# A change to a kernel

A Trainium2 kernel in Tile for eight cores. Each change is traced through the code before it is run; then its result is given, and at the end why.

## The inputs

From the reference program:

~~~python
D_MODEL = 1024
BATCH = 1
SEQ = 1024
DEPTH = 1
GRID_W = 64
CTX_LEN = 256
DA_HEADS = 4
DA_HEAD_DIM = 64
DA_V_DIM = 2 * DA_HEAD_DIM
DA_WIDTH = DA_HEADS * DA_V_DIM
HG_HEADS = 4
HG_HEAD_DIM = 128
HG_WIDTH = HG_HEADS * HG_HEAD_DIM
MIX_WIDTH = DA_WIDTH + HG_WIDTH
IN_WIDTH = 3 * DA_WIDTH + 5 * HG_WIDTH
SPLITS = (DA_WIDTH, 2 * DA_WIDTH, 3 * DA_WIDTH, 3 * DA_WIDTH + HG_WIDTH,
          3 * DA_WIDTH + 2 * HG_WIDTH, 3 * DA_WIDTH + 3 * HG_WIDTH, 3 * DA_WIDTH + 4 * HG_WIDTH)
CTX_KV_END = 3 * DA_WIDTH + 3 * HG_WIDTH
CTX_SPLITS = (DA_WIDTH, 2 * DA_WIDTH, 2 * DA_WIDTH + HG_WIDTH, 2 * DA_WIDTH + 2 * HG_WIDTH)
CHUNK = 64
Q_BLOCK = 128
N_EXPERTS = 16
CAPACITY_FACTOR = 2
EXPERT_FF = 1024
ROPE_THETA = 10000.0
NORM_EPS = 1e-6
kernel_name = "hybrid_diffattn_hgrn2_ecmoe_dit_layer"
_drawn_inputs = setup_float32
def setup_float32(seed: int = 0) -> dict:
    key = jax.random.key(0)
    ks = jax.random.split(key, 24)
    D = D_MODEL
    def nrm(k, shape, scale):
        return jax.random.normal(k, shape, jnp.float32) * scale
    return {
        "x": nrm(ks[0], (BATCH, SEQ, D), 1.0),
        "c": nrm(ks[1], (BATCH, D), 1.0),
        "ctx": nrm(ks[2], (BATCH, CTX_LEN, D), 1.0),
        "c_ctx": nrm(ks[3], (D,), 1.0),
        "w_ada": nrm(ks[4], (DEPTH, D, 6 * D), 0.5 * D ** -0.5),
        "b_ada": nrm(ks[5], (DEPTH, 6 * D), 0.02),
        "norm_pre_mix": 1.0 + nrm(ks[6], (DEPTH, D), 0.05),
        "norm_post_mix": 1.0 + nrm(ks[7], (DEPTH, D), 0.05),
        "norm_pre_ffn": 1.0 + nrm(ks[8], (DEPTH, D), 0.05),
        "norm_post_ffn": 1.0 + nrm(ks[9], (DEPTH, D), 0.05),
        "w_in": nrm(ks[10], (DEPTH, D, IN_WIDTH), D ** -0.5),
        "da_lambda_q1": nrm(ks[11], (DEPTH, DA_HEAD_DIM), 0.1),
        "da_lambda_k1": nrm(ks[12], (DEPTH, DA_HEAD_DIM), 0.1),
        "da_lambda_q2": nrm(ks[13], (DEPTH, DA_HEAD_DIM), 0.1),
        "da_lambda_k2": nrm(ks[14], (DEPTH, DA_HEAD_DIM), 0.1),
        "da_subln": 1.0 + nrm(ks[15], (DEPTH, DA_V_DIM), 0.05),
        "hg_lower_bound": nrm(ks[16], (DEPTH + 1, 2, HG_WIDTH), 0.5),
        "hg_norm": 1.0 + nrm(ks[17], (DEPTH, HG_HEAD_DIM), 0.05),
        "w_out": nrm(ks[18], (DEPTH, MIX_WIDTH, D), MIX_WIDTH ** -0.5),
        "w_router": nrm(ks[19], (DEPTH, D, N_EXPERTS), D ** -0.5),
        "w_gate": nrm(ks[20], (DEPTH, N_EXPERTS, D, EXPERT_FF), D ** -0.5),
        "w_up": nrm(ks[21], (DEPTH, N_EXPERTS, D, EXPERT_FF), D ** -0.5),
        "w_down": nrm(ks[22], (DEPTH, N_EXPERTS, EXPERT_FF, D), EXPERT_FF ** -0.5),
    }
def setup_float32(seed=0):
    import zlib
    import numpy as np
    out = dict(_drawn_inputs(seed))
    spreads = {}
    factors = {'norm_post_ffn': 3.816,
     'da_lambda_k1': 2.731,
     'da_lambda_q2': 3.598,
     'da_lambda_k2': 4.412,
     'da_subln': 2.896}
    for name, (base, spread) in spreads.items():
        noise = np.random.default_rng([zlib.crc32(name.encode()), seed]).standard_normal(out[name].shape)
        drawn = base * np.exp(spread * noise) if base else spread * noise
        out[name] = jnp.asarray(drawn.astype(out[name].dtype))
    for name, factor in factors.items():
        out[name] = (out[name] * factor).astype(out[name].dtype)
    return out
def setup_inputs():
    return {k: jnp.asarray(v).astype(jnp.bfloat16) for k, v in setup_float32(0).items()}
~~~

## The kernel

This version passes the check below. Parts that the changes do not touch are left out, as marked.

~~~python
import numpy as np
import ml_dtypes
from concourse import mybir
import concourse.bass as bass
from concourse.kernels.custom_comms.mesh import (
    tile_mesh_allgather_device,
    tile_mesh_alltoall_device,
)
dt = mybir.dt
Alu = mybir.AluOpType
AF = mybir.ActivationFunctionType
AX = mybir.AxisListType
F16, F32, BF = dt.float16, dt.float32, dt.bfloat16
RG = [list(range(8))]
# ... lines 15 to 22 left out
def _tables():
# ... lines 24 to 29 left out
    sgn = np.concatenate([-np.ones(16), np.ones(16), -np.ones(16), np.ones(16)])
    sin = sin * sgn[None]
    cs = np.stack([np.concatenate([cos, cos], 1).T, np.concatenate([sin, sin], 1).T], 1)
    rope = cs.astype(np.float16)
    c4 = cs.reshape(128, 2, 8, 2, 64)
    ropeq = np.stack([c4[:, :, :, d].reshape(128, 2, 512) for d in range(2)]).astype(np.float16)
    ident = np.eye(128)
# ... lines 37 to 47 left out
def kernel(tc, ins, outs):
    nc = tc.nc
    V, A, G, T = nc.vector, nc.scalar, nc.gpsimd, nc.tensor
    pid = nc.partition_id()
    hd = pid // 2
    dr = pid % 2
# ... lines 54 to 62 left out
    with ExitStack() as st:
        P = st.enter_context(tc.sbuf_pool(name="persist", bufs=1))
        W = st.enter_context(tc.sbuf_pool(name="wts", bufs=1, side="right"))
        phP = ExitStack()
        PS = phP.enter_context(tc.psum_pool(name="ps", bufs=2))
        def big(name, dtype=F32):
            n = 1536 if dtype == F32 else 3072
            return PS.tile([128, n], dtype, name=name, tag="big")
        def small(name, dtype=F32):
            n = 512 if dtype == F32 else 1024
            return PS.tile([128, n], dtype, name=name, tag="s")
# ... lines 74 to 81 left out
        id32 = P.tile([128, 128], F32, name="id32")
        idb = P.tile([128, 128], BF, name="idb")
        sgn = P.tile([128, 4], F32, name="sgn")
# ... lines 85 to 87 left out
        cols = P.tile([128, 84], F32, name="cols")
        ident, perm, tri, iot = (c16[:, i * 128 : (i + 1) * 128] for i in range(4))
# ... lines 90 to 97 left out
        phI = ExitStack()
# ... lines 99 to 104 left out
        xown = P.tile([128, 1024], BF, name="xown")
# ... lines 106 to 124 left out
        win = {}
        late = []
        def winload(n, off):
            win[n] = A0.tile([128, 8, 128], BF, name="w_" + n)
# ... lines 129 to 135 left out
        wr = P.tile([128, 8, 16], BF, name="wr")
        nc.sync.dma_start(out=wr[:], in_=ins["w_router"][0].rearrange("(k p) x -> p k x", p=128))
        def sigmoid_chain(dst, src, scale=-1.0):
            A.activation(dst, src, AF.Exp, scale=scale)
            V.tensor_scalar(out=dst, in0=dst, scalar1=1e18, scalar2=None, op0=Alu.min)
            A.activation(dst, dst, AF.Ln, bias=1.0)
            A.activation(dst, dst, AF.Exp, scale=-1.0)
        csg = X0.tile([128, 2], F32, name="csg")
        cs16 = A0.tile([128, 2], F16, name="cs16")
        sigmoid_chain(csg[:], cin[:])
        V.tensor_tensor(out=cs16[:], in0=csg[:], in1=cin[:], op=Alu.mult)
# ... lines 147 to 158 left out
        V.tensor_scalar(out=xro[:], in0=xown[:], scalar1=rx[:, 0:1], scalar2=None, op0=Alu.mult)
        V.tensor_scalar(out=xco[:], in0=xcown[:], scalar1=rx[0:32, 1:2], scalar2=None, op0=Alu.mult)
# ... lines 161 to 184 left out
        V.tensor_copy(out=cols[:], in_=pc[:, 0:84])
# ... lines 186 to 190 left out
        V.tensor_scalar(out=b1[:], in0=cols[:, 40:48], scalar1=1.0, scalar2=None, op0=Alu.add)
# ... lines 192 to 194 left out
        V.tensor_reduce(out=mA[:].rearrange("p a b -> p (a b)"), in_=recv32[0][:, :, 320:352].rearrange("p r x -> p x r"), axis=AX.X, op=Alu.add)
        bcc = lambda a: a.unsqueeze(1).to_broadcast([128, 2, 8])
        V.tensor_tensor(out=gs1[:], in0=mA[:, 8:16, :].rearrange("p k c -> p c k"), in1=bcc(b1[:]), op=Alu.add)
        V.tensor_tensor(out=gs1[:], in0=gs1[:], in1=bcc(cols[:, 0:8]), op=Alu.mult)
        V.tensor_tensor(out=sh1[:], in0=mA[:, 0:8, :].rearrange("p k c -> p c k"), in1=bcc(cols[:, 32:40]), op=Alu.add)
        hT = A0.tile([128, 8, 1280], F16, name="hT")
        ev = None
        for k in range(8):
            src = recv[k // 4][:, :, (k % 4) * 160 : (k % 4) * 160 + 160]
            dst = hT[:, k, 256:1280].rearrange("p (r t) -> p r t", t=128)
            V.tensor_scalar(
                out=hT[:, k, 0:256].rearrange("p (r t) -> p r t", t=32), in0=src[:, :, 128:160], scalar1=gs1[:, 1, k : k + 1],
                scalar2=sh1[:, 1, k : k + 1], op0=Alu.mult, op1=Alu.add,
            )
            if k % 2 == 0:
                i_ = V.tensor_scalar(
                    out=dst, in0=src[:, :, 0:128], scalar1=gs1[:, 0, k : k + 1], scalar2=sh1[:, 0, k : k + 1], op0=Alu.mult, op1=Alu.add,
                )
                ev, last_h = ev or i_, i_
            else:
                A.activation(dst, src[:, :, 0:128], AF.Identity, bias=sh1[:, 0, k : k + 1], scale=gs1[:, 0, k : k + 1])
        hTo = P.tile([128, 8, 128], F16, name="hTo")
        for k in range(8):
            G.tensor_scalar(
                out=hTo[:, k], in0=mine[k // 4][:, (k % 4) * 160 : (k % 4) * 160 + 128], scalar1=gs1[:, 0, k : k + 1], scalar2=sh1[:, 0, k : k + 1], op0=Alu.mult, op1=Alu.add,
            )
        late.append(winload("q", hd * 128))
        wvi = A0.tile([128, 8, 256], BF, name="wvi")
        late.append(nc.sync.dma_start(out=wvi[:, :, 0:128], in_=wv[:, :, bass.ds(hd * 128 + 1024, 128)]))
        late.append(nc.sync.dma_start(out=wvi[:, :, 128:256], in_=wv[:, :, bass.ds(hd * 128 + 2560, 128)]))
        rope = A0.tile([128, 2, 1024], F16, name="rope")
        late.append(nc.sync.dma_start(out=rope[:], in_=rope_d[:, :, :]))
        ropeq = A0.tile([128, 2, 512], F16, name="ropeq")
        late.append(nc.sync.dma_start(out=ropeq[:], in_=ropeq_d.rearrange("d p c t -> p d c t")[:, bass.ds(dr, 1)].rearrange("p d c t -> p (d c) t")))
        late.append(winload("hq", hd * 128 + 3072))
        wa2 = W.tile([128, 8192], BF, name="wa2", tag="w_gate0")
        late.append(nc.sync.dma_start(out=wa2[:, 0:4096], in_=ins["w_ada"][0, bass.ds(pid * 128, 128), 2048:6144]))
        wg_in = wa2[:, 4096:8192].rearrange("p (k x) -> p k x", k=8)
        late.append(nc.sync.dma_start(out=wg_in, in_=wv[:, :, 3584:4096]))
        def wload(pool, n, e_, tag=None):
            w_ = pool.tile([128, 8, 1024], BF, name=f"{n}{e_}", tag=tag or f"{n}{e_}")
            src = ins["w_out"][0] if n == "w_out" else ins[n][0, e_]
            src = src.rearrange("(k p) f -> p k f", p=128)
            for q_ in range(2):
                i_ = nc.sync.dma_start(out=w_[:, 4 * q_ : 4 * q_ + 4], in_=src[:, 4 * q_ : 4 * q_ + 4])
                late.append(i_)
            return w_
        wo = wload(W, "w_out", 0)
        for i_ in late:
            after(i_, ev)
        phX.close()
        SEG = ((0, 512), (512, 512), (1024, 256))
        H0 = phA.enter_context(tc.sbuf_pool(name="pH", bufs=1, reuse_waits="tile"))
        def mm(ps, w, lo, n, ks=range(8)):
            for k in ks:
                for o in range(0, n, 512):
                    w_ = min(512, n - o)
# ... lines 252 to 261 stand in the diff
        V.tensor_scalar(out=lbc[:, 0:1], in0=lbc[:, 0:1], scalar1=1e18, scalar2=1.0, op0=Alu.min, op1=Alu.add)
# ... lines 263 to 369 stand in the diff
                for i in range(4):
# ... lines 371 to 399 stand in the diff
        def S(i, sub):
            sps = aS[i, sub] = big("sps")
# ... lines 402 to 409 stand in the diff
            nm = aM[i, sub] = H0.tile([128, 1], F32, name="nm", tag="nm", bufs=3)
            V.tensor_scalar(out=nm[:], in0=mx[:], scalar1=-0.125, scalar2=None, op0=Alu.mult)
        def EX(i, sub):
            p16 = H0.tile([128, 1280], F16, name="p16", tag="p16", bufs=4)
            sm = H0.tile([128, 1], F32, name="sm", tag="sm", bufs=4)
            aP[i, sub] = p16, sm
            A.activation(p16[:], aS[i, sub][:, 0:1280], AF.Exp, bias=aM[i, sub][:, 0:1], scale=0.125, accum_out=sm[:])
        def SM(i, sub):
            sm = aP[i, sub][1]
            V.reciprocal(out=sm[:], in_=sm[:])
            if sub == 1:
                V.tensor_tensor(out=sm[:], in0=sm[:], in1=lam[:, 2:3], op=Alu.mult)
            d_ = aG[i, sub] = H0.tile([128, 128], F16, name="dg", tag="dg", bufs=4)
            V.tensor_scalar(out=d_[:], in0=ident, scalar1=sm[:, 0:1], scalar2=None, op0=Alu.mult)
        def AP(i, seg):
            if seg == 0:
                aT[i] = H0.tile([128, 1280], F16, name="aT", tag="aT", bufs=2)
            lo, n = SEG[seg]
            aps = small("aps")
# ... lines 429 to 444 stand in the diff
            pn = small("pn")
            T.matmul(pn[:], lhsT=ones16[:], rhs=osq_[:], start=True, stop=True)
            rn = H0.tile([128, 512], F32, name="rn")
            rsqrt(rn[:], pn[:], 1.0 / 128, rn[:])
            V.scalar_tensor_tensor(out=sda[:].rearrange("p a b -> p (a b)"), in0=oda[:], scalar=sub8[:, 0:1], in1=rn[:], op0=Alu.mult, op1=Alu.mult)
            tile_mesh_alltoall_device(tc, rda[:], sda[:], replica_groups=RG)
        pdf = pdS[:].rearrange("p a b c -> p (a b) c")
        nslot = [m + dr * (31 - 2 * m) for m in range(32)]
        at = lambda t_, m: t_[:, bass.ds(nslot[m], 1), :].rearrange("p a b -> p (a b)")
        ch_m = iter(range(31))
        def CH(n=1):
# ... lines 456 to 586 stand in the diff
                T.matmul(pO[:, i * 128 : i * 128 + 128], lhsT=vi[:, 2 + blk, 128:256], rhs=scT[:, blk * 128 : blk * 128 + 128], start=True, stop=False)
                for j in range(4):
# ... lines 589 to 595 stand in the diff
        inp = lambda k: rda[:, 2 * k : 2 * k + 2, :].rearrange("p a b -> p (a b)") if k < 4 else yin[:, (k - 4) * 128 : (k - 3) * 128]
        osum = Q0.tile([128, 512], F32, name="osum")
        yin = Q0.tile([128, 512], F16, name="yin")
        osq = Q0.tile([128, 512], BF, name="osq")
        rr = Q0.tile([128, 512], F32, name="rr", tag="t4", bufs=3)
        yps = big("yps")
        yT = big("yT")
        def ytok(ks):
            for k in ks:
                for g in range(2):
                    T.matmul(yps[:, g * 512 : g * 512 + 512], lhsT=inp(k), rhs=wo[:, k, g * 512 : g * 512 + 512], start=(k == 0), stop=(k == 7))
        def ychan(ks):
            for k in ks:
                for d in range(8):
                    T.matmul(yT[:, d * 128 : d * 128 + 128], lhsT=wo[:, k, d * 128 : d * 128 + 128], rhs=inp(k), start=False, stop=(k == 7 and d % 4 == 3))
        for g in range(2):
            T.matmul(yT[:, g * 512 : g * 512 + 512], lhsT=ident, rhs=zer[:], start=True, stop=False)
        wps = small("wps")
        for i in range(5):
            T.matmul(wps[:], lhsT=ident, rhs=shg[:, 0:4].rearrange("p a b -> p (a b)"), start=True, stop=True)
        ev = V.tensor_tensor(
            out=osum[:].rearrange("p (a b) -> p a b", a=4), in0=rhg[:, 0:8:2, :], in1=rhg[:, 1:8:2, :], op=Alu.add
        )
        A.activation(osq[:], osum[:], AF.Square)
        V.tensor_tensor(out=osum[:], in0=osum[:], in1=sg[:], op=Alu.mult)
        ytok(range(4))
        pss = small("pss")
# ... lines 623 to 625 left out
        V.tensor_tensor(out=yin[:], in0=rr[:], in1=osum[:], op=Alu.mult)
# ... lines 627 to 629 left out
        wt[("w_gate", 1)] = wload(Q0, "w_gate", 1)
        for i_ in late:
            after(i_, ev)
        st2 = Q0.tile([128, 8], F32, name="st2")
        yT32 = Q0.tile([128, 1024], F32, name="yT32", tag="t4", bufs=3)
        yb = Q0.tile([128, 1024], F32, name="yb", tag="t4", bufs=3)
        for g in range(2):
            c_, d_ = slice(g * 512, g * 512 + 512), slice(512 - g * 512, 1024 - g * 512)
            A.activation(junk[:, c_], yps[:, c_], AF.Square, accum_out=st2[:, g : g + 1])
            V.tensor_tensor(out=yb[:, d_], in0=yps[:, d_], in1=bc[0][:, d_], op=Alu.mult)
        V.tensor_tensor(out=st2[:, 0:1], in0=st2[:, 0:1], in1=st2[:, 1:2], op=Alu.add)
        rsqrt(st2[:, 1:2], st2[:, 0:1], 1.0 / 1024, st2[:, 2:3])
        x1 = Q0.tile([128, 1024], F32, name="x1")
        A.activation(yT32[:, 0:512], yT[:, 0:512], AF.Copy)
        A.activation(yT32[:, 512:1024], yT[:, 512:1024], AF.Copy)
        for g in range(2):
            c_ = slice(g * 512, g * 512 + 512)
            V.scalar_tensor_tensor(out=x1[:, c_], in0=yb[:, c_], scalar=st2[:, 1:2], in1=xown[:, c_], op0=Alu.mult, op1=Alu.add)
            A.activation(junk[:, c_], x1[:, c_], AF.Square, accum_out=st2[:, 3 + g : 4 + g])
        V.tensor_tensor(out=st2[:, 3:4], in0=st2[:, 3:4], in1=st2[:, 4:5], op=Alu.add)
# ... lines 650 to 654 left out
        V.scalar_tensor_tensor(out=lg[:], in0=ply[:, 0:16], scalar=st2[:, 1:2], in1=lgab[:, 0:16], op0=Alu.mult, op1=Alu.add)
        V.scalar_tensor_tensor(out=lg[:], in0=lg[:], scalar=st2[:, 5:6], in1=lgab[:, 16:32], op0=Alu.mult, op1=Alu.add)
        sm2 = Q0.tile([128, 4], F32, name="sm2")
        V.tensor_reduce(out=sm2[:, 0:1], in_=lg[:], axis=AX.X, op=Alu.max, negate=True)
# ... lines 659 to 662 left out
        V.reciprocal(out=sm2[:, 2:3], in_=sm2[:, 1:2])
# ... lines 664 to 677 left out
        V.tensor_scalar(out=naf[:], in0=afm[:], scalar1=-(1.0 + 2.0**-23), scalar2=-1e-37, op0=Alu.mult, op1=Alu.add)
# ... lines 679 to 715 left out
        V.tensor_tensor(out=sl[:].rearrange("p a b -> p (a b)"), in0=pp[:, 0:16], in1=mk[:].rearrange("p a b -> p (a b)"), op=Alu.mult)
        V.tensor_scalar(out=sl[:], in0=sl[:], scalar1=-1.0, scalar2=None, op0=Alu.add)
# ... lines 718 to 738 left out
        TQ = 32
# ... lines 740 to 746 left out
        def gate_up(e_, g):
            wg, wu, _ = wts(e_)
# ... lines 749 to 753 left out
            i_ = A.activation(sgm[:], pG[:, 0:512], AF.Silu)
            V.tensor_tensor(out=hid[e_][:, g * 512 : g * 512 + 512], in0=sgm[:], in1=pG[:, 512:1024], op=Alu.mult)
            return i_
        def turn(e_, small=small):
# ... lines 758 to 766 left out
        def down(e_, g):
# ... lines 768 to 771 left out
            o_ = yo[e_][:, g * 512 : g * 512 + 512]
# ... lines 773 to 777 left out
        def sc(q_, d2, on_act):
# ... lines 779 to 788 left out
            o_ = fs[:, :, d2 * 2 : d2 * 2 + 2].rearrange("p r d t -> p d r t")
            i_ = pf_[:].rearrange("p (d r t) -> p d r t", d=2, r=8)
# ... lines 791 to 799 left out
        def fin_a(q_):
# ... lines 801 to 806 left out
            src = pz[:, 0:256].rearrange("p (d t) -> p d t", t=TQ)
# ... lines 808 to 831 left out
        V.tensor_copy(out=afb[:], in_=afm[:])
# ... lines 833 to 836 left out
        V.tensor_copy(out=asl[:], in_=pa[:, 0:2])
# ... lines 838 to 843 left out
        PT = st.enter_context(tc.psum_pool(name="pt", bufs=8, reuse_waits="tile"))
        def tb(name, dtype=F32):
            return PT.tile([128, 512 if dtype == F32 else 1024], dtype, name=name, tag="b")
        with tc.manual_schedule(engines={mybir.EngineType.PE, mybir.EngineType.Activation, mybir.EngineType.DVE}):
# ... lines 848 to 876 left out
~~~

## The check

Each version is built for the chip and then run in the instruction-level simulator with its race detector on. The run must end, and the outputs must be finite and agree with the reference within bounds. A version can fail by a data race, a semaphore race, a deadlock, NaN or inf, wrong values, a read of memory that it has not written, or a refusal by the build. The simulator fills memory that was never written with NaN and refuses most reads of bytes that still belong to an earlier tile. Tile gives a tile its slot at its first write; tiles of one tag take their slots in the order in which the code first writes them, while other ready work may be reordered; a deadlock over slots is found when the kernel is built.

## Change 1, to the kernel above

~~~diff
--- before.py
+++ after.py
@@ -252,10 +252,12 @@
                     T.matmul(ps[:, o : o + w_], lhsT=w[:, k, :], rhs=hT[:, k, lo + o : lo + o + w_], start=(k == 0), stop=(k == 7))
         msk = H0.tile([128, 512], dt.uint16, name="msk")
         nc.gpsimd.dma_start(out=msk[:], in_=mask_d.rearrange("d p f -> p d f")[:, bass.ds(dr, 1), :].rearrange("p d f -> p (d f)"))
-        zps, kps = big("zps"), big("kps")
-        for ks in (range(4), range(4, 8)):
-            mm(zps, win["f"], 0, 1280, ks)
-            mm(kps, win["k"], 0, 1280, ks)
+        scT = H0.tile([128, 1024], F16, name="scT")
+        G.memset(scT[:], 0.0)
+        one32 = H0.tile([128, 128], F32, name="one32")
+        G.memset(one32[:], 1.0)
+        wr32 = H0.tile([128, 8, 16], F32, name="wr32")
+        G.tensor_copy(out=wr32[:], in_=wr[:])
         lbc = P.tile([128, 3], F32, name="lbc")
         V.tensor_tensor(out=lbc[:, 0:1], in0=cols[:, 83:84], in1=cols[:, 82:83], op=Alu.subtract)
         A.activation(lbc[:, 0:1], lbc[:, 0:1], AF.Exp)
@@ -263,107 +265,91 @@
         V.reciprocal(out=lbc[:, 0:1], in_=lbc[:, 0:1])
         V.tensor_scalar(out=lbc[:, 1:2], in0=lbc[:, 0:1], scalar1=-1.0, scalar2=1.0, op0=Alu.mult, op1=Alu.add)
         V.tensor_scalar(out=lbc[:, 2:3], in0=lbc[:, 0:1], scalar1=1.0, scalar2=-1.0, op0=Alu.mult, op1=Alu.add)
-        e = H0.tile([128, 1284], F32, name="e", tag="f32", bufs=3)[:, 0:1280]
-        sigmoid_chain(e[:], zps[:, 0:1280])
+        zps, kps = big("zps"), big("kps")
+        f32t = lambda name: H0.tile([128, 1284], F32, name=name, tag="f32", bufs=3)
         kT = H0.tile([128, 1280], F16, name="kT")
         kraw = H0.tile([128, 1024], F16, name="kraw", tag="kq")
-        A.activation(kraw[:], kps[:, 256:1280], AF.Copy)
-        V.tensor_copy(out=kT[:, 0:256], in_=kps[:, 0:256])
-        lf = H0.tile([128, 1284], F32, name="lf", tag="f32", bufs=3)[:, 0:1280]
-        A.activation(lf[:], e[:], AF.Ln, bias=lbc[:, 0:1], scale=lbc[:, 1:2])
+        qraw = H0.tile([128, 512], F16, name="qraw", tag="qo")
+        qT = H0.tile([128, 512], F16, name="qT")
         kk = H0.tile([128, 1280], F16, name="kk")
-        lfs = H0.tile([128, 1284], F32, name="lfs", tag="f32", bufs=3)
-        V.memset(lfs[:, 0:2], 0.0)
-        V.memset(lfs[:, 1282:1284], 0.0)
-        V.tensor_scalar(out=lfs[:, 2:1282], in0=lf[:], scalar1=-5.4, scalar2=sgn[:, 0:1], op0=Alu.max, op1=Alu.mult)
         zero = P.tile([128, 1], F32, name="zero")
         V.memset(zero[:], 0.0)
         E = H0.tile([128, 1282], F32, name="E")
-        V.tensor_tensor_scan(out=E[:], data0=lfs[:, bass.ds(1 - dr, 1282)], data1=zero[:, 0:1].to_broadcast([128, 1282]), initial=0.0, op0=Alu.add, op1=Alu.add)
-        G.tensor_scalar(out=kk[:], in0=e[:], scalar1=lbc[:, 2:3], scalar2=lbc[:, 1:2], op0=Alu.mult, op1=Alu.add)
-        qps = small("qps")
+        vi = H0.tile([128, 10, 256], F16, name="vi")
         hTq = hT[:, :, 256:1280].rearrange("p k (j t) -> p k j t", t=128)
-        for k in range(8):
-            T.matmul(qps[:, 0:512], lhsT=win["q"][:, k, :], rhs=hTq[:, k, :, bass.ds(dr * 64, 64)], start=(k == 0), stop=(k == 7))
-        qraw = H0.tile([128, 512], F16, name="qraw", tag="qo")
-        A.activation(qraw[:], qps[:, 0:512], AF.Copy)
-        def rope_apply(dst, raw, cs, sn):
+        r3 = lambda a: a.rearrange("p (n c) -> p n c", c=32)
+        El = r3(E[:, 257:1281])
+        ropes = {}
+        def rope_a(key, raw, cs, sn):
             pr = small("pr")
             T.matmul(pr[:], lhsT=perm, rhs=raw, start=True, stop=True)
             t1 = H0.tile([128, 512], F16, name="rt1", tag="rt1", bufs=2)
             t2 = H0.tile([128, 512], F16, name="rt2", tag="rt2", bufs=2)
+            G.tensor_tensor(out=t2[:], in0=raw, in1=cs, op=Alu.mult)
             V.tensor_tensor(out=t1[:], in0=pr[:], in1=sn, op=Alu.mult)
-            G.tensor_tensor(out=t2[:], in0=raw, in1=cs, op=Alu.mult)
+            ropes[key] = t1, t2
+        def rope_b(key, dst):
+            t1, t2 = ropes[key]
             V.tensor_tensor(out=dst, in0=t1[:], in1=t2[:], op=Alu.add)
-        qT = H0.tile([128, 512], F16, name="qT")
-        rope_apply(qT[:], qraw[:], ropeq[:, 0], ropeq[:, 1])
-        for i in range(2):
-            rope_apply(kT[:, 256 + 512 * i : 768 + 512 * i], kraw[:, 512 * i : 512 * i + 512], rope[:, 0, 512 * i : 512 * i + 512], rope[:, 1, 512 * i : 512 * i + 512])
-        pm2 = small("pm2")
-        for ch in range(16, 48):
-            T.matmul(pm2[:, ch - 16 : ch - 15], lhsT=wa2[:, (ch - 16) * 128 : (ch - 15) * 128], rhs=cs16[:, 0:1], start=True, stop=True)
+        pvt = {}
+        def PV(tt):
+            if tt % 2 == 0:
+                pvt[tt // 2] = small("pv")
+            pv = pvt[tt // 2]
+            o = (tt % 2) * 256
+            for k in range(8):
+                T.matmul(pv[:, o : o + 256], lhsT=hT[:, k, tt * 128 : tt * 128 + 128], rhs=wvi[:, k, :], start=(k == 0), stop=(k == 7))
+        def VE(t2):
+            A.activation(vi[:, t2 * 2 : t2 * 2 + 2, :].rearrange("p a b -> p (a b)"), pvt[t2][:], AF.Copy)
         modB = A0.tile([128, 32], F32, name="modB")
         modBall = A0.tile([128, 8, 32], F32, name="modBall")
-        V.tensor_copy(out=modB[:], in_=pm2[:, 0:32])
-        tile_mesh_allgather_device(tc, modBall[:], modB[:], "R p f -> S p R f", replica_groups=RG)
         mB = P.tile([128, 32], F32, name="mB")
-        V.tensor_reduce(out=mB[:], in_=modBall[:].rearrange("p r x -> p x r"), axis=AX.X, op=Alu.add)
-        V.tensor_tensor(out=mB[:], in0=mB[:], in1=cols[:, 48:80], op=Alu.add)
-        vi = H0.tile([128, 10, 256], F16, name="vi")
-        for g5 in range(2):
-            pv = big("pv")
-            for i in range(5):
+        sg = P.tile([128, 512], F16, name="sg")
+        pgs = H0.tile([128, 512], F32, name="pgs")
+        def MODB():
+            pm2 = small("pm2")
+            for ch in range(16, 48):
+                T.matmul(pm2[:, ch - 16 : ch - 15], lhsT=wa2[:, (ch - 16) * 128 : (ch - 15) * 128], rhs=cs16[:, 0:1], start=True, stop=True)
+            V.tensor_copy(out=modB[:], in_=pm2[:, 0:32])
+            tile_mesh_allgather_device(tc, modBall[:], modB[:], "R p f -> S p R f", replica_groups=RG)
+        def MODSUM():
+            V.tensor_reduce(out=mB[:], in_=modBall[:].rearrange("p r x -> p x r"), axis=AX.X, op=Alu.add)
+            V.tensor_tensor(out=mB[:], in0=mB[:], in1=cols[:, 48:80], op=Alu.add)
+        def PG():
+            pg = small("pg")
+            for h in range(4):
                 for k in range(8):
-                    tt = g5 * 5 + i
-                    T.matmul(pv[:, i * 256 : i * 256 + 256], lhsT=hT[:, k, tt * 128 : tt * 128 + 128], rhs=wvi[:, k, :], start=(k == 0), stop=(k == 7))
-            A.activation(vi[:, g5 * 5 : g5 * 5 + 5, :].rearrange("p a b -> p (a b)"), pv[:, 0:1280], AF.Copy)
-        sg = P.tile([128, 512], F16, name="sg")
-        pg = small("pg")
-        for h in range(4):
-            for k in range(8):
-                T.matmul(pg[:, h * 128 : h * 128 + 128], lhsT=wg_in[:, k, h * 128 : h * 128 + 128], rhs=hTo[:, k, :], start=(k == 0), stop=(k == 7))
-        pgs = H0.tile([128, 512], F32, name="pgs")
-        A.activation(pgs[:], pg[:], AF.Copy)
-        r3 = lambda a: a.rearrange("p (n c) -> p n c", c=32)
-        El = r3(E[:, 257:1281])
+                    T.matmul(pg[:, h * 128 : h * 128 + 128], lhsT=wg_in[:, k, h * 128 : h * 128 + 128], rhs=hTo[:, k, :], start=(k == 0), stop=(k == 7))
+            A.activation(pgs[:], pg[:], AF.Copy)
         prv = H0.tile([128, 32], F32, name="prv")
         end = H0.tile([128, 32], F32, name="end")
         ectx = H0.tile([128, 1], F32, name="ectx")
         gch = H0.tile([128, 32], F32, name="gch")
+        gct = H0.tile([128, 32], F32, name="gct")
         kw = H0.tile([128, 1280], F16, name="kw")
-        V.tensor_copy(out=prv[:], in_=E[:, bass.ds(dr * 33 + 256, 993)][:, 0:993:32])
-        V.tensor_copy(out=end[:], in_=E[:, bass.ds(288 - dr * 31, 993)][:, 0:993:32])
-        V.tensor_copy(out=ectx[:], in_=E[:, bass.ds(256 - dr * 255, 1)])
-        x32 = H0.tile([128, 1284], F32, name="x32", tag="f32", bufs=3)[:, 0:1024]
         xw = H0.tile([128, 1280], F16, name="xw", tag="xw", bufs=2)
-        A.activation(xw[:, 0:256], E[:, 1:257], AF.Exp, bias=ectx[:, 0:1], scale=-1.0)
-        V.tensor_tensor(out=r3(x32[:]), in0=end[:].unsqueeze(2).to_broadcast([128, 32, 32]), in1=El, op=Alu.subtract)
-        A.activation(xw[:, 256:1280], x32[:], AF.Exp)
-        V.tensor_tensor(out=kw[:], in0=kk[:], in1=xw[:], op=Alu.mult)
-        V.tensor_tensor(out=gch[:], in0=end[:], in1=prv[:], op=Alu.subtract)
-        A.activation(gch[:], gch[:], AF.Exp)
-        gct = H0.tile([128, 32], F32, name="gct")
-        V.tensor_scalar(out=gct[:], in0=gch[:, ::-1], scalar1=sgn[:, 1:2], scalar2=None, op0=Alu.mult)
-        V.scalar_tensor_tensor(out=gct[:], in0=gch[:], scalar=sgn[:, 2:3], in1=gct[:], op0=Alu.mult, op1=Alu.add)
         kTok = H0.tile([128, 10, 128], F16, name="kTok")
-        for g in range(2):
-            pk = small("pk", F16)
+        hq = H0.tile([128, 1024], F16, name="hq")
+        Sall = H0.tile([128, 32, 128], F16, name="Sall")
+        pdS = H0.tile([128, 8, 4, 128], F16, name="pdS")
+        pkt = {}
+        def PK(g):
+            pk = pkt[g] = small("pk", F16)
             for i in range(5):
                 T.transpose(pk[:, i * 128 : i * 128 + 128], kw[:, (g * 5 + i) * 128 : (g * 5 + i) * 128 + 128], ident)
-            V.tensor_copy(out=kTok[:, g * 5 : g * 5 + 5, :].rearrange("p a b -> p (a b)"), in_=pk[:, 0:640])
-        hq = H0.tile([128, 1024], F16, name="hq")
+        def KTOK(g):
+            V.tensor_copy(out=kTok[:, g * 5 : g * 5 + 5, :].rearrange("p a b -> p (a b)"), in_=pkt[g][:, 0:640])
         def HQ(g):
             hqps = small("hqps")
             mm(hqps, win["hq"], 256 + 512 * g, 512)
             A.activation(hq[:, g * 512 : g * 512 + 512], hqps[:], AF.Copy)
-        HQ(0)
-        Sall = H0.tile([128, 32, 128], F16, name="Sall")
-        ps0 = small("ps0")
-        for i in range(2):
-            T.matmul(ps0[:, 0:128], lhsT=kTok[:, i, :], rhs=vi[:, i, 128:256], start=(i == 0), stop=(i == 1))
-        V.tensor_copy(out=Sall[:, bass.ds(31 * dr, 1), :].rearrange("p a b -> p (a b)"), in_=ps0[:, 0:128])
-        pdS = H0.tile([128, 8, 4, 128], F16, name="pdS")
-        for g in range(2):
+        def S0():
+            ps0 = small("ps0")
+            for i in range(2):
+                T.matmul(ps0[:, 0:128], lhsT=kTok[:, i, :], rhs=vi[:, i, 128:256], start=(i == 0), stop=(i == 1))
+            V.tensor_copy(out=Sall[:, bass.ds(31 * dr, 1), :].rearrange("p a b -> p (a b)"), in_=ps0[:, 0:128])
+        pdt = {}
+        def PD(g):
             pdb = big("pdb")
             pds = small("pds")
             for j in range(4):
@@ -371,29 +357,26 @@
                     r0, tt = 32 * j, 2 + g * 4 + i
                     o_ = pdb[:, j * 512 + i * 128 : j * 512 + i * 128 + 128] if j < 3 else pds[:, i * 128 : i * 128 + 128]
                     T.matmul(o_, lhsT=kTok[r0 : r0 + 32, tt, :], rhs=vi[r0 : r0 + 32, tt, 128:256], start=True, stop=True, tile_position=(r0, 0))
-            big_o, big_i = pdS[:, g * 4 : g * 4 + 4, 0:3, :].rearrange("p a j b -> p j a b"), pdb[:].rearrange("p (j a b) -> p j a b", j=3, b=128)
-            sm_o, sm_i = pdS[:, g * 4 : g * 4 + 4, 3, :], pds[:].rearrange("p (a b) -> p a b", b=128)
-            if g == 0:
-                A.activation(big_o, big_i, AF.Copy)
-                V.tensor_copy(out=sm_o, in_=sm_i)
+            pdt[g] = (
+                (pdS[:, g * 4 : g * 4 + 4, 0:3, :].rearrange("p a j b -> p j a b"), pdb[:].rearrange("p (j a b) -> p j a b", j=3, b=128)),
+                (pdS[:, g * 4 : g * 4 + 4, 3, :], pds[:].rearrange("p (a b) -> p a b", b=128)),
+            )
+        def PDE(g, part, on_act):
+            o_, i_ = pdt[g][part]
+            if on_act:
+                A.activation(o_, i_, AF.Copy)
             else:
-                V.tensor_copy(out=big_o, in_=big_i)
-                A.activation(sm_o, sm_i, AF.Copy)
-        HQ(1)
+                V.tensor_copy(out=o_, in_=i_)
+        lam = P.tile([128, 4], F32, name="lam")
+        lt = P.tile([128, 2, 64], F32, name="lt")
+        sub8 = P.tile([128, 1], F32, name="sub8")
         with tc.issue_after(last_h.ins):
-            lam = P.tile([128, 4], F32, name="lam")
-            lt = P.tile([128, 2, 64], F32, name="lt")
             V.tensor_tensor(out=lt[:], in0=lamr[:, 0:4:2, :], in1=lamr[:, 1:4:2, :], op=Alu.mult)
             V.tensor_reduce(out=lam[:, 0:2], in_=lt[:], axis=AX.X, op=Alu.add)
             A.activation(lam[:, 0:2], lam[:, 0:2], AF.Exp)
             V.tensor_tensor(out=lam[:, 2:3], in0=lam[:, 1:2], in1=lam[:, 0:1], op=Alu.subtract)
             V.tensor_scalar(out=lam[:, 2:3], in0=lam[:, 2:3], scalar1=-0.2, scalar2=None, op0=Alu.add)
-            sub8 = P.tile([128, 1], F32, name="sub8")
             V.tensor_scalar(out=sub8[:], in0=cols[:, 80:81], scalar1=0.8, scalar2=None, op0=Alu.mult)
-        phI.close()
-        W2 = st.enter_context(tc.sbuf_pool(name="wts2", bufs=1, side="right", reuse_waits="tile"))
-        wt = {("w_up", 0): wload(W2, "w_up", 0)}
-        wt[("w_down", 0)] = wload(W2, "w_down", 0)
         sda = P.tile([128, 8, 64], F16, name="sda")
         rda = P.tile([128, 8, 64], F16, name="rda")
         aS, aM, aP, aG, aT = {}, {}, {}, {}, {}
@@ -402,8 +385,6 @@
             r0 = 64 * sub
             for lo, n in SEG:
                 T.matmul(sps[:, lo : lo + n], lhsT=qT[r0 : r0 + 64, i * 128 : i * 128 + 128], rhs=kT[r0 : r0 + 64, lo : lo + n], start=True, stop=True)
-            for _ in range(3):
-                T.matmul(sps[:, 1280:1536], lhsT=ident, rhs=kT[:, 0:256], start=True, stop=True)
         def MX(i, sub):
             mx = H0.tile([128, 1], F32, name="mx", tag="mx", bufs=3)
             V.tensor_reduce(out=mx[:], in_=aS[i, sub][:, 0:1280], axis=AX.X, op=Alu.max)
@@ -429,16 +410,13 @@
             for o in range(0, n, 128):
                 for sub in range(2):
                     T.matmul(aps[:, o : o + 128], lhsT=aP[i, sub][0][:, lo + o : lo + o + 128], rhs=aG[i, sub][:], start=(sub == 0), stop=(sub == 1))
-            if seg == 1:
-                V.tensor_copy(out=aT[i][:, lo : lo + n], in_=aps[:, 0:n])
-            else:
-                A.activation(aT[i][:, lo : lo + n], aps[:, 0:n], AF.Copy)
+            A.activation(aT[i][:, lo : lo + n], aps[:, 0:n], AF.Copy)
+        oda = H0.tile([128, 512], F16, name="oda", tag="qo")
         def AV(i):
             po = small("po")
             for kt in range(10):
                 T.matmul(po[:, 0:128], lhsT=vi[:, kt, 0:128], rhs=aT[i][:, kt * 128 : kt * 128 + 128], start=(kt == 0), stop=(kt == 9))
             A.activation(oda[:, i * 128 : i * 128 + 128], po[:, 0:128], AF.Copy)
-        oda = H0.tile([128, 512], F16, name="oda", tag="qo")
         def attend_end():
             osq_ = H0.tile([128, 512], BF, name="osq_")
             A.activation(osq_[:], oda[:], AF.Square)
@@ -456,131 +434,94 @@
             for m in [m_ for _, m_ in zip(range(n), ch_m)]:
                 V.scalar_tensor_tensor(out=at(Sall, m + 1), in0=at(Sall, m), scalar=gct[:, m : m + 1], in1=at(pdf, m), op0=Alu.mult, op1=Alu.add)
         qx = H0.tile([128, 1024], F16, name="qx", tag="kq")
-        x32b = H0.tile([128, 1284], F32, name="x32", tag="f32", bufs=3)[:, 0:1024]
-        G.tensor_tensor(out=r3(x32b[:]), in0=El, in1=prv[:].unsqueeze(2).to_broadcast([128, 32, 32]), op=Alu.subtract)
-        xq = H0.tile([128, 1280], F16, name="xw", tag="xw", bufs=2)
-        A.activation(xq[:, 0:1024], x32b[:], AF.Exp)
-        G.tensor_tensor(out=qx[:], in0=hq[:], in1=xq[:, 0:1024], op=Alu.mult)
-        x32c = H0.tile([128, 1284], F32, name="x32", tag="f32", bufs=3)[:, 0:1024]
-        G.tensor_tensor(out=r3(x32c[:]), in0=El, in1=El[:, :, 16:17].to_broadcast([128, 32, 32]), op=Alu.subtract)
         ep = H0.tile([128, 1024], BF, name="ep")
         en = H0.tile([128, 1024], BF, name="en")
+        xs = {}
+        def XQ0():
+            xs["q"] = f32t("x32")[:, 0:1024]
+            G.tensor_tensor(out=r3(xs["q"]), in0=El, in1=prv[:].unsqueeze(2).to_broadcast([128, 32, 32]), op=Alu.subtract)
+        def XC0():
+            xs["c"] = f32t("x32")[:, 0:1024]
+            G.tensor_tensor(out=r3(xs["c"]), in0=El, in1=El[:, :, 16:17].to_broadcast([128, 32, 32]), op=Alu.subtract)
+        def XQ1():
+            xq = H0.tile([128, 1280], F16, name="xw", tag="xw", bufs=2)
+            A.activation(xq[:, 0:1024], xs["q"], AF.Exp)
+            G.tensor_tensor(out=qx[:], in0=hq[:], in1=xq[:, 0:1024], op=Alu.mult)
         def EPN(sgn_):
-            t32 = H0.tile([128, 1284], F32, name="ep32" if sgn_ > 0 else "en32", tag="f32", bufs=3)[:, 0:1024]
-            A.activation(t32[:], x32c[:], AF.Exp, scale=sgn_)
+            t32 = f32t("ep32" if sgn_ > 0 else "en32")[:, 0:1024]
+            A.activation(t32, xs["c"], AF.Exp, scale=sgn_)
             if sgn_ > 0:
-                G.tensor_tensor(out=ep[:], in0=hq[:], in1=t32[:], op=Alu.mult)
+                G.tensor_tensor(out=ep[:], in0=hq[:], in1=t32, op=Alu.mult)
             else:
-                G.tensor_tensor(out=en[:], in0=kk[:, 256:1280], in1=t32[:], op=Alu.mult)
-        with tc.manual_schedule(engines={mybir.EngineType.PE, mybir.EngineType.Activation, mybir.EngineType.DVE}):
-            S(0, 0)
-            S(0, 1)
-            MX(0, 0)
-            CH()
-            EX(0, 0)
-            MX(0, 1)
-            CH()
-            S(1, 0)
-            SM(0, 0)
-            EPN(1.0)
-            EX(0, 1)
-            S(1, 1)
-            MX(1, 0)
-            SM(0, 1)
-            CH()
-            EX(1, 0)
-            for i in range(4):
-                AP(i, 0)
-                if i < 3:
-                    MX(i + 1, 1)
-                    CH()
-                AP(i, 1)
-                AP(i, 2)
-                if i < 3:
-                    EX(i + 1, 1)
-                    if i == 0:
-                        EPN(-1.0)
-                    SM(i + 1, 0)
-                    CH()
-                if i < 2:
-                    S(i + 2, 0)
-                AV(i)
-                if i < 2:
-                    S(i + 2, 1)
-                    MX(i + 2, 0)
-                    EX(i + 2, 0)
-                if i < 3:
-                    SM(i + 1, 1)
-                    CH(2)
-            CH(31)
-        wt[("w_gate", 0)] = wload(W, "w_gate", 0)
+                G.tensor_tensor(out=en[:], in0=kk[:, 256:1280], in1=t32, op=Alu.mult)
         vec = P.tile([128, 4, 8], F32, name="vec")
-        G.tensor_tensor(out=vec[:, 0], in0=mB[:, 0:8], in1=cols[:, 8:16], op=Alu.mult)
-        G.tensor_scalar(out=vec[:, 1], in0=mB[:, 16:24], scalar1=1.0, scalar2=None, op0=Alu.add)
-        G.tensor_tensor(out=vec[:, 1], in0=vec[:, 1], in1=cols[:, 16:24], op=Alu.mult)
-        G.tensor_copy(out=vec[:, 2], in_=mB[:, 8:16])
-        G.tensor_tensor(out=vec[:, 3], in0=mB[:, 24:32], in1=cols[:, 24:32], op=Alu.mult)
         bc = [P.tile([128, 1024], F32 if i == 0 else F16, name=f"bc{i}") for i in range(3)]
-        pvr = small("pvr")
-        T.transpose(pvr[0:32, 0:128], vec[:].rearrange("p a b -> p (a b)"), id32[:])
-        vr32 = H0.tile([32, 128], F32, name="vr32")
-        vr16 = H0.tile([32, 128], F16, name="vr16")
-        V.tensor_copy(out=vr32[:], in_=pvr[0:32, 0:128])
-        V.tensor_copy(out=vr16[:], in_=pvr[0:32, 0:128])
-        DP = st.enter_context(tc.tile_pool(name="rows_d", bufs=1, space=bass.MemoryType.DRAM))
-        d32 = DP.tile([8, 128], F32, name="d32")
-        d16 = DP.tile([32, 128], F16, name="d16")
-        nc.gpsimd.dma_start(out=d32[:, :], in_=vr32[0:8, :])
-        nc.gpsimd.dma_start(out=d16[:, :], in_=vr16[:, :])
-        for i in range(3):
-            src = d32[:, :] if i == 0 else d16[8 * i : 8 * i + 8, :]
-            nc.sync.dma_start(out=bc[i][:], in_=src.rearrange("a b -> (a b)").unsqueeze(0).to_broadcast([128, 1024]))
-        wr32 = H0.tile([128, 8, 16], F32, name="wr32")
-        G.tensor_copy(out=wr32[:], in_=wr[:])
         wr1 = H0.tile([128, 8, 16], F32, name="wr1")
         wrx = H0.tile([128, 8, 16], F32, name="wrx")
         wr3 = H0.tile([128, 8, 3, 16], BF, name="wr3")
-        G.tensor_tensor(out=wr1[:], in0=wr32[:], in1=vec[:, 1].unsqueeze(2).to_broadcast([128, 8, 16]), op=Alu.mult)
         wr2 = P.tile([128, 8, 16], F32, name="wr2")
-        G.tensor_tensor(out=wr2[:], in0=wr1[:], in1=vec[:, 0].unsqueeze(2).to_broadcast([128, 8, 16]), op=Alu.mult)
         wsh = H0.tile([128, 8, 16], F32, name="wsh")
-        G.tensor_tensor(out=wsh[:], in0=wr32[:], in1=vec[:, 2].unsqueeze(2).to_broadcast([128, 8, 16]), op=Alu.mult)
         wsr = H0.tile([128, 16], F32, name="wsr")
-        V.tensor_reduce(out=wsr[:], in_=wsh[:].rearrange("p k x -> p x k"), axis=AX.X, op=Alu.add)
-        one32 = H0.tile([128, 128], F32, name="one32")
-        G.memset(one32[:], 1.0)
-        G.tensor_copy(out=wr3[:, :, 0], in_=wr1[:])
-        G.tensor_tensor(out=wrx[:], in0=wr1[:], in1=wr3[:, :, 0], op=Alu.subtract)
-        G.tensor_copy(out=wr3[:, :, 1], in_=wrx[:])
-        G.tensor_tensor(out=wrx[:], in0=wrx[:], in1=wr3[:, :, 1], op=Alu.subtract)
-        G.tensor_copy(out=wr3[:, :, 2], in_=wrx[:])
-        scT = H0.tile([128, 1024], F16, name="scT")
-        G.memset(scT[:], 0.0)
-        for g in range(2):
+        def VEC():
+            G.tensor_tensor(out=vec[:, 0], in0=mB[:, 0:8], in1=cols[:, 8:16], op=Alu.mult)
+            G.tensor_scalar(out=vec[:, 1], in0=mB[:, 16:24], scalar1=1.0, scalar2=None, op0=Alu.add)
+            G.tensor_tensor(out=vec[:, 1], in0=vec[:, 1], in1=cols[:, 16:24], op=Alu.mult)
+            G.tensor_copy(out=vec[:, 2], in_=mB[:, 8:16])
+            G.tensor_tensor(out=vec[:, 3], in0=mB[:, 24:32], in1=cols[:, 24:32], op=Alu.mult)
+            G.tensor_tensor(out=wr1[:], in0=wr32[:], in1=vec[:, 1].unsqueeze(2).to_broadcast([128, 8, 16]), op=Alu.mult)
+            G.tensor_tensor(out=wr2[:], in0=wr1[:], in1=vec[:, 0].unsqueeze(2).to_broadcast([128, 8, 16]), op=Alu.mult)
+            G.tensor_tensor(out=wsh[:], in0=wr32[:], in1=vec[:, 2].unsqueeze(2).to_broadcast([128, 8, 16]), op=Alu.mult)
+            G.tensor_copy(out=wr3[:, :, 0], in_=wr1[:])
+            G.tensor_tensor(out=wrx[:], in0=wr1[:], in1=wr3[:, :, 0], op=Alu.subtract)
+            G.tensor_copy(out=wr3[:, :, 1], in_=wrx[:])
+            G.tensor_tensor(out=wrx[:], in0=wrx[:], in1=wr3[:, :, 1], op=Alu.subtract)
+            G.tensor_copy(out=wr3[:, :, 2], in_=wrx[:])
+        def ROWS():
+            pvr = small("pvr")
+            T.transpose(pvr[0:32, 0:128], vec[:].rearrange("p a b -> p (a b)"), id32[:])
+            vr32 = H0.tile([32, 128], F32, name="vr32")
+            vr16 = H0.tile([32, 128], F16, name="vr16")
+            V.tensor_copy(out=vr32[:], in_=pvr[0:32, 0:128])
+            V.tensor_copy(out=vr16[:], in_=pvr[0:32, 0:128])
+            DP = st.enter_context(tc.tile_pool(name="rows_d", bufs=1, space=bass.MemoryType.DRAM))
+            d32 = DP.tile([8, 128], F32, name="d32")
+            d16 = DP.tile([32, 128], F16, name="d16")
+            nc.sync.dma_start(out=d32[:, :], in_=vr32[0:8, :])
+            nc.sync.dma_start(out=d16[:, :], in_=vr16[:, :])
+            for i in range(3):
+                src = d32[:, :] if i == 0 else d16[8 * i : 8 * i + 8, :]
+                nc.sync.dma_start(out=bc[i][:], in_=src.rearrange("a b -> (a b)").unsqueeze(0).to_broadcast([128, 1024]))
+        lgab = P.tile([128, 32], F32, name="lgab")
+        def LGAB():
+            V.tensor_reduce(out=wsr[:], in_=wsh[:].rearrange("p k x -> p x k"), axis=AX.X, op=Alu.add)
+            xoT = H0.tile([128, 1024], BF, name="xoT", tag="xoT")
+            pxo = small("pxo", BF)
+            for k in range(8):
+                T.transpose(pxo[:, k * 128 : k * 128 + 128], xown[:, k * 128 : k * 128 + 128], idb[:])
+            A.activation(xoT[:], pxo[:], AF.Copy)
+            plg = xs["plg"] = small("plg")
+            for k in range(8):
+                T.matmul(plg[:, 0:48], lhsT=xoT[:, k * 128 : k * 128 + 128], rhs=wr3[:, k].rearrange("p a b -> p (a b)"), start=(k == 0), stop=(k == 7))
+            T.matmul(plg[:, 64:80], lhsT=one32[:], rhs=wsr[:], start=True, stop=True)
+            V.tensor_reduce(out=lgab[:, 0:16], in_=plg[:, 0:48].rearrange("p (a b) -> p b a", a=3), axis=AX.X, op=Alu.add)
+            V.tensor_copy(out=lgab[:, 16:32], in_=plg[:, 64:80])
+        def PQ(g):
             pq = small("pq")
             for i in range(4):
                 b = (g * 4 + i) * 128
                 T.matmul(pq[:, i * 128 : i * 128 + 128], lhsT=en[:, b : b + 128], rhs=ep[:, b : b + 128], start=True, stop=True)
             V.copy_predicated(out=scT[:, g * 512 : g * 512 + 512], mask=msk[:], data=pq[:])
-        xoT = H0.tile([128, 1024], BF, name="xoT", tag="xoT")
-        pxo = small("pxo", BF)
-        for k in range(8):
-            T.transpose(pxo[:, k * 128 : k * 128 + 128], xown[:, k * 128 : k * 128 + 128], idb[:])
-        A.activation(xoT[:], pxo[:], AF.Copy)
-        plg = small("plg")
-        for k in range(8):
-            T.matmul(plg[:, 0:48], lhsT=xoT[:, k * 128 : k * 128 + 128], rhs=wr3[:, k].rearrange("p a b -> p (a b)"), start=(k == 0), stop=(k == 7))
-        T.matmul(plg[:, 64:80], lhsT=one32[:], rhs=wsr[:], start=True, stop=True)
-        lgab = P.tile([128, 32], F32, name="lgab")
-        V.tensor_reduce(out=lgab[:, 0:16], in_=plg[:, 0:48].rearrange("p (a b) -> p b a", a=3), axis=AX.X, op=Alu.add)
-        V.tensor_copy(out=lgab[:, 16:32], in_=plg[:, 64:80])
-        attend_end()
         sgt = H0.tile([128, 512], F32, name="sgt")
-        sigmoid_chain(sgt[:], pgs[:])
-        V.scalar_tensor_tensor(out=sg[:], in0=sgt[:], scalar=cols[:, 81:82], in1=pgs[:], op0=Alu.mult, op1=Alu.mult)
+        def GATE():
+            A.activation(sgt[:], pgs[:], AF.Exp, scale=-1.0)
+            G.tensor_scalar(out=sgt[:], in0=sgt[:], scalar1=1e18, scalar2=None, op0=Alu.min)
+            A.activation(sgt[:], sgt[:], AF.Ln, bias=1.0)
+            A.activation(sgt[:], sgt[:], AF.Exp, scale=-1.0)
+            G.tensor_scalar(out=pgs[:], in0=pgs[:], scalar1=cols[:, 81:82], scalar2=None, op0=Alu.mult)
+            G.tensor_tensor(out=sg[:], in0=sgt[:], in1=pgs[:], op=Alu.mult)
         shg = P.tile([128, 8, 128], F16, name="shg")
         rhg = P.tile([128, 8, 128], F16, name="rhg")
-        for g in range(2):
+        def PO(g):
             pO = small("pO")
             for i in range(4):
                 blk = g * 4 + i
@@ -589,7 +530,151 @@
                     c_ = i * 128 + j * 32
                     T.matmul(pO[:, c_ : c_ + 32], lhsT=Sall[:, blk * 4 + j, :], rhs=qx[:, blk * 128 + j * 32 : blk * 128 + j * 32 + 32], start=False, stop=(j == 3))
             (V.tensor_copy if g else (lambda out, in_: A.activation(out, in_, AF.Copy)))(out=shg[:, g * 4 : g * 4 + 4].rearrange("p a b -> p (a b)"), in_=pO[:])
-        tile_mesh_alltoall_device(tc, rhg[:], shg[:], replica_groups=RG, stream=1)
+        with tc.manual_schedule(engines={mybir.EngineType.PE, mybir.EngineType.Activation, mybir.EngineType.DVE}):
+            mm(zps, win["f"], 0, 1280, range(4))
+            mm(kps, win["k"], 0, 1280, range(4))
+            mm(zps, win["f"], 0, 1280, range(4, 8))
+            qps = small("qps")
+            for k in range(8):
+                T.matmul(qps[:, 0:512], lhsT=win["q"][:, k, :], rhs=hTq[:, k, :, bass.ds(dr * 64, 64)], start=(k == 0), stop=(k == 7))
+            mm(kps, win["k"], 0, 1280, range(4, 8))
+            e = f32t("e")[:, 0:1280]
+            A.activation(e, zps[:, 0:1280], AF.Exp, scale=-1.0)
+            V.tensor_scalar(out=e, in0=e, scalar1=1e18, scalar2=None, op0=Alu.min)
+            A.activation(qraw[:], qps[:, 0:512], AF.Copy)
+            A.activation(e, e, AF.Ln, bias=1.0)
+            rope_a("q", qraw[:], ropeq[:, 0], ropeq[:, 1])
+            rope_b("q", qT[:])
+            PV(0)
+            A.activation(e, e, AF.Exp, scale=-1.0)
+            for i in range(2):
+                A.activation(kraw[:, i * 512 : i * 512 + 512], kps[:, 256 + i * 512 : 768 + i * 512], AF.Copy)
+            V.tensor_copy(out=kT[:, 0:256], in_=kps[:, 0:256])
+            lf = f32t("lf")[:, 0:1280]
+            A.activation(lf, e, AF.Ln, bias=lbc[:, 0:1], scale=lbc[:, 1:2])
+            for i in range(2):
+                rope_a(i, kraw[:, 512 * i : 512 * i + 512], rope[:, 0, 512 * i : 512 * i + 512], rope[:, 1, 512 * i : 512 * i + 512])
+            for i in range(2):
+                rope_b(i, kT[:, 256 + 512 * i : 768 + 512 * i])
+            G.tensor_scalar(out=kk[:], in0=e, scalar1=lbc[:, 2:3], scalar2=lbc[:, 1:2], op0=Alu.mult, op1=Alu.add)
+            lfs = f32t("lfs")
+            V.memset(lfs[:, 0:2], 0.0)
+            V.memset(lfs[:, 1282:1284], 0.0)
+            V.tensor_scalar(out=lfs[:, 2:1282], in0=lf, scalar1=-5.4, scalar2=sgn[:, 0:1], op0=Alu.max, op1=Alu.mult)
+            PV(1)
+            VE(0)
+            MODB()
+            S(0, 0)
+            S(0, 1)
+            V.tensor_tensor_scan(out=E[:], data0=lfs[:, bass.ds(1 - dr, 1282)], data1=zero[:, 0:1].to_broadcast([128, 1282]), initial=0.0, op0=Alu.add, op1=Alu.add)
+            PV(2)
+            PV(3)
+            VE(1)
+            V.tensor_copy(out=prv[:], in_=E[:, bass.ds(dr * 33 + 256, 993)][:, 0:993:32])
+            V.tensor_copy(out=end[:], in_=E[:, bass.ds(288 - dr * 31, 993)][:, 0:993:32])
+            V.tensor_copy(out=ectx[:], in_=E[:, bass.ds(256 - dr * 255, 1)])
+            x32 = f32t("x32")[:, 0:1024]
+            V.tensor_tensor(out=r3(x32), in0=end[:].unsqueeze(2).to_broadcast([128, 32, 32]), in1=El, op=Alu.subtract)
+            PV(4)
+            PV(5)
+            VE(2)
+            A.activation(xw[:, 0:256], E[:, 1:257], AF.Exp, bias=ectx[:, 0:1], scale=-1.0)
+            MX(0, 0)
+            A.activation(xw[:, 256:1280], x32, AF.Exp)
+            EX(0, 0)
+            V.tensor_tensor(out=kw[:], in0=kk[:], in1=xw[:], op=Alu.mult)
+            MX(0, 1)
+            PG()
+            V.tensor_tensor(out=gch[:], in0=end[:], in1=prv[:], op=Alu.subtract)
+            XQ0()
+            PK(0)
+            PK(1)
+            KTOK(0)
+            KTOK(1)
+            EX(0, 1)
+            A.activation(gch[:], gch[:], AF.Exp)
+            SM(0, 0)
+            S(1, 0)
+            PV(6)
+            PV(7)
+            VE(3)
+            MODSUM()
+            XC0()
+            XQ1()
+            VEC()
+            MX(1, 0)
+            SM(0, 1)
+            PV(8)
+            PV(9)
+            VE(4)
+            V.tensor_scalar(out=gct[:], in0=gch[:, ::-1], scalar1=sgn[:, 1:2], scalar2=None, op0=Alu.mult)
+            V.scalar_tensor_tensor(out=gct[:], in0=gch[:], scalar=sgn[:, 2:3], in1=gct[:], op0=Alu.mult, op1=Alu.add)
+            S0()
+            PD(0)
+            EX(1, 0)
+            PDE(0, 0, True)
+            PDE(0, 1, False)
+            HQ(0)
+            PD(1)
+            PDE(1, 1, True)
+            PDE(1, 0, False)
+            HQ(1)
+            EPN(1.0)
+            CH()
+            AP(0, 0)
+            S(1, 1)
+            MX(1, 1)
+            AP(0, 1)
+            AP(0, 2)
+            EX(1, 1)
+            CH()
+            S(2, 0)
+            EPN(-1.0)
+            AV(0)
+            SM(1, 0)
+            MX(2, 0)
+            CH(2)
+            EX(2, 0)
+            SM(1, 1)
+            ROWS()
+            for i in range(1, 4):
+                if i < 3:
+                    S(i + 1, 1)
+                AP(i, 0)
+                if i < 3:
+                    MX(i + 1, 1)
+                CH(2)
+                AP(i, 1)
+                AP(i, 2)
+                if i < 3:
+                    EX(i + 1, 1)
+                    SM(i + 1, 0)
+                if i == 1:
+                    S(3, 0)
+                    MX(3, 0)
+                CH(2)
+                AV(i)
+                if i == 1:
+                    EX(3, 0)
+                    PQ(0)
+                    PQ(1)
+                if i < 3:
+                    SM(i + 1, 1)
+                CH(2)
+                if i == 2:
+                    LGAB()
+                    GATE()
+            attend_end()
+            CH(31)
+            PO(0)
+            PO(1)
+            tile_mesh_alltoall_device(tc, rhg[:], shg[:], replica_groups=RG, stream=1)
+        phI.close()
+        W2 = st.enter_context(tc.sbuf_pool(name="wts2", bufs=1, side="right", reuse_waits="tile"))
+        wt = {}
+        wt[("w_gate", 0)] = wload(W, "w_gate", 0)
+        wt[("w_up", 0)] = wload(W2, "w_up", 0)
+        wt[("w_down", 0)] = wload(W2, "w_down", 0)
         phA.close()
         Q0 = st.enter_context(tc.sbuf_pool(name="pB", bufs=1, reuse_waits="tile"))
         wts = lambda e_: [wt[(n, e_)] for n in ("w_gate", "w_up", "w_down")]
~~~

### Trace

1. Diff by hunk.
- Hunk 1 moves `scT`, `one32` and `wr32` earlier (Pool memsets and a copy); `zps`/`kps` matmuls move down.
- Hunk 2 turns the projection, rope, V, gate, `kw`, `kTok`, `hq`, `S0` and `PD` code into functions. `pv` goes from tag "big" to tag "s", 256 columns per token tile. `f32t` wraps tag "f32". `phI.close()`, W2 and its loads leave.
- Hunk 3 drops the filler matmuls into `sps[:, 1280:1536]`.
- Hunk 4 evacuates every `aps` on ACT; `oda` (tag "qo") is declared earlier.
- Hunk 5 makes functions of `XQ0`, `XC0`, `XQ1`, `EPN`, `VEC`, `ROWS`, `LGAB`, `PQ`, `GATE`, `PO`; row DMAs go from Pool to SP; the gate multiplies go to Pool.
- Hunk 6 is one `manual_schedule` over PE, ACT and DVE; then `phI.close()`, W2 and the three weight loads.

2. PSUM tag "big": 1536 fp32 is 6144 bytes, three banks, two slots, six banks; tag "s" takes two more, eight in all. Does the big order close on itself? The writes run zps, kps, S(0,0), S(0,1), S(1,0), pdb0, pdb1, S(1,1), S(2,0), S(2,1), S(3,0), S(3,1). S(0,0) needs zps free: its only reader, `A.activation(e, zps[:, 0:1280], AF.Exp, scale=-1.0)`, stands earlier. S(0,1) needs kps free: the two `kraw` copies and the `kT` copy stand earlier. S(1,0) needs MX(0,0) and EX(0,0), earlier. pdb0 needs EX(0,1); pdb1 needs EX(1,0); S(1,1) needs PDE(0,0); S(2,0) needs PDE(1,0); all earlier. S(3,1) in trip i=2 needs EX(2,1) of trip i=1. Every release precedes its claim in code order, so no cycle.

3. PSUM tag "s", two slots: qps, pr(q), pv0, pr(0), pr(1), pm2, and so on. `pvt[0]` is held from PV(0) until `VE(0)`, which follows both rope pieces. Can pr(1) get a slot? pr(0) is freed by `V.tensor_tensor(out=t1[:], in0=pr[:], in1=sn, op=Alu.mult)` in its own call, so a slot from the free pool is available while pv0 keeps the other. Later pk0 and pk1 take both, after pg and pv2 have been read; pvt[3] follows both KTOKs. pxo is read before plg is written. This tag also has no cycle.

4. Accumulation in pv: PV(0) finishes columns 0:256 with `stop=(k == 7)`; PV(1) starts at column 256 and clears the bank's bits. The Trainium skill's PSUM page says a first matmul clears bits, not data, so the finished half stays. Both groups are closed before VE reads 512 columns.

5. Tag "f32", three slots: e, lf, lfs, x32, q, c, ep32, en32. Before x32, q and c claim slots, e, lf and lfs have had their last reads in code order: e's last readers are the `lf` Ln and the Pool `kk`, both earlier; lf is read by the `lfs` op; lfs is read by the scan; ep32 can take x32's slot after the second `xw` Exp; en32 can take q's after XQ1's Exp. p16 with four slots: EX(2,0) follows AP(0,2), EX(3,0) follows AP(1,2). Closed.

6. Moved reads: who writes each operand before its first read? `kw` reads `kk` and `xw`, both written earlier. S0 reads kTok 0..1 (KTOK(0)) and vi 0..1 (VE(0)). PD(0) reads vi 2..5 (VE(1), VE(2)); PD(1) reads vi 6..9 (VE(3), VE(4)). VEC reads `mB` after MODSUM.

7. XQ1 reads `hq`: `G.tensor_tensor(out=qx[:], in0=hq[:], in1=xq[:, 0:1024], op=Alu.mult)`. Is hq filled there? The only writer is `A.activation(hq[:, g * 512 : g * 512 + 512], hqps[:], AF.Copy)` inside `HQ(g)`. The calls in the schedule run `MODSUM()`, `XC0()`, `XQ1()`, `VEC()`, `MX(1, 0)`, `SM(0, 1)`, PV(8), PV(9), VE(4), gct, S0, PD(0), EX(1,0), PDE, and only then `HQ(0)`, PD(1), PDE, `HQ(1)`. The def of HQ issues nothing by itself. In the old order HQ(0) and HQ(1) both stood ahead of the multiply into `qx`.

8. Could a dependency still put HQ first? Tile follows the order in which accesses are traced: with the read traced first, there is no earlier writer to wait for, and the later ACT copies become writes after a read. `hq` is a fresh tile with its own default tag, 1024 fp16, and no memset touches it. The Pool multiply therefore takes all 1024 columns from bytes that this tile never received. The slot is given at the first write, so at XQ1 the tile has not even been given one by a writer. The bytes are either unwritten (NaN) or an earlier tile's.

9. Does anything rewrite `qx` later? No; `PO` uses `rhs=qx[...]` directly, so bad bytes would reach `shg` and the all-to-all. `EPN(1.0)` also reads hq, but after HQ(1), so `ep` is sound.

10. Remaining places. CH starts after PDE(1, …), so the slots of both directions are filled. kraw and qx share "kq": kraw's readers in the rope calls precede. GATE's Pool ops touch SBUF only; the in-place `pgs` scaling follows the Exp that reads pgs. `d32`/`d16` are DRAM tiles written, then read, under Tile's tracking. W's w_gate0 load reuses wa2's slot after MODB and PG. H0's tiles and tags keep their sizes, so no space growth shows.

11. Weighing: slot order, banks and legality close. The one certain fault is the read of `hq` in XQ1, with both writers traced later; it holds on every schedule. The nearest alternative label is NaN in `qx` as its consequence, or the builder objecting to a tile read before its first write. The forecast is a read of memory never written.

Verdict before the run: it reads memory that it has not written, or goes out of bounds (chance of passing: 3 in 100).

### Result

The version read memory that it had not written, or went out of bounds.

~~~text
concourse.bass_interp.WorkerFailure: Worker process crashed during simulation: 1 (exit code 1), 8 (exit code 1)
Worker 1 raised RuntimeError: Attempt to read data for sbuf tensor hq_353 (id: 76) accessed memory that's potentially conflicting with
- recv1_187 (line 163, id: 36)
(The other workers' errors are in this exception's `raised`, and on stderr.)
~~~

## Trying a fix

Step 7 found this fault. The refused tile `hq_353` is the `hq` that `XQ1()` multiplies before either `HQ(g)` call, and `recv1_187` is an earlier owner of some of its bytes. The repair traces `XQ1()` after `HQ(1)`; no other read of `hq` stands too early.

~~~diff
--- before.py
+++ after.py
@@ -601,5 +601,4 @@
             MODSUM()
             XC0()
-            XQ1()
             VEC()
             MX(1, 0)
@@ -620,4 +619,5 @@
             PDE(1, 0, False)
             HQ(1)
+            XQ1()
             EPN(1.0)
             CH()
~~~

Both halves of `hq` now have their writers ahead of the multiply. The "f32" tile of `XQ0()` is held longer, but its Exp still precedes `en32`, which claims that slot; `ep32` takes the slot of `x32`. The second "xw" slot and "kq" are free by then, and `qx` is first read in `PO`. No space is added. What remains is a fault that the early stop hid, in the collectives or the late weight loads. Chance of passing: 82 in 100.

The patched version passed the check.

The pass confirms that both `HQ` calls now precede the multiply and that nothing the first failure hid stops the run; the patched version was not run on a chip. The patch cures the fault. It gives up the early place of the Exp in `XQ1()`, which now follows both `HQ` evacuations on ACT although it does not read `hq`. Calling `HQ(0)` and `HQ(1)` before `XQ1()` is another place to mend, untested. The hunks were not tested one by one.

## Why change 1 failed

The deciding rule, from the stated check: most reads of bytes that still belong to an earlier tile, made before the new tile writes them, are refused. Tile orders accesses as they are traced, so it adds no wait for a writer that is traced later. Before change 1 both `HQ` calls stood ahead of the multiply into `qx`, which protected it.

A chip would be harmed too (not run): `qx` would hold products of stale bytes, no line rewrites it, and `PO` feeds it to matmuls.

The trace in hindsight. Steps 7 and 8 decided it and hold. Step 1 is false in its hunk numbering: the diff has seven hunks, not six. "Hunk 3 drops the filler matmuls" is hunk 4; `phI.close()`, W2 and its loads leave in hunk 3, not 2; the `aps` evacuation is hunk 5, the functions from `XQ0` on hunk 6, and the single `manual_schedule` hunk 7. Step 1 also says that the projection, `kw` and `hq` code is turned into functions: the `zps`, `kps` and `qps` matmuls and the `kw` multiply stand inline in the schedule, and `HQ` was a function before. The rope code was a function too, `rope_apply`, which the change splits in two, and `EPN`, which step 1 lists among the code made into functions, was one already. No conclusion hangs on this. Recounts of the PSUM and "f32" slot orders, the `p16` slots and the `vi` ranges agree. The first result answers step 8's open pair in part: another tile's bytes are among those read. The patched version's pass also answers step 3's free-slot question for the build.

To carry over. When straight-line code is turned into functions called in a new order, list for each read the calls that write the bytes it takes, and check that those calls are traced before it. Calls that write other parts of the tile may come later: `CH` reads one slot of `Sall` before the later slots are written. Include in the check a Pool operation that follows another engine's work inside the same function.
